# A change to a kernel

A Trainium2 kernel in Tile for eight cores. Each change is traced through the code before it is run; then its result is given, and at the end why.

## The inputs

From the reference program:

~~~python
D_MODEL = 1024
BATCH = 1
SEQ = 512
DEPTH = 1
ML_HEADS = 4
ML_HEAD_DIM = 128
ML_WIDTH = ML_HEADS * ML_HEAD_DIM
ML_CHUNK = 64
CONV_WIDTH = 4
AT_HEADS = 8
AT_HEAD_DIM = 64
AT_WIDTH = AT_HEADS * AT_HEAD_DIM
MIX_WIDTH = ML_WIDTH + AT_WIDTH
MOBA_BLOCK = 256
MOBA_TOPK = 3
MOBA_QCHUNK = 64
EPS = 1e-6
PROJ_SIZES = (2 * ML_WIDTH, ML_WIDTH, ML_WIDTH, ML_WIDTH, ML_HEADS, ML_HEADS, AT_WIDTH, AT_WIDTH, AT_WIDTH, AT_WIDTH)
PROJ_WIDTH = 4 * ML_WIDTH + ML_WIDTH + 2 * ML_HEADS + 4 * AT_WIDTH
kernel_name = 'hybrid_mlstm_moba_alibi'
_drawn_inputs = setup_float32
def setup_float32(seed: int = 0) -> dict:
    key = jax.random.key(0)
    ks = jax.random.split(key, 12)
    f32 = jnp.float32
    x = jax.random.normal(ks[0], (BATCH, SEQ, D_MODEL), f32)
    norm_w = 1.0 + 0.05 * jax.random.normal(ks[1], (DEPTH, D_MODEL), f32)
    w_in = jax.random.normal(ks[2], (DEPTH, D_MODEL, PROJ_WIDTH), f32) * D_MODEL ** -0.5
    b_igate = 0.1 * jax.random.normal(ks[3], (DEPTH, ML_HEADS), f32)
    b_fgate = jnp.linspace(3.0, 6.0, ML_HEADS, dtype=f32)[None, :] + 0.1 * jax.random.normal(ks[4], (DEPTH, ML_HEADS), f32)
    conv_w = jax.random.normal(ks[5], (DEPTH, CONV_WIDTH, 2 * ML_WIDTH), f32) * CONV_WIDTH ** -0.5
    conv_b = 0.02 * jax.random.normal(ks[6], (DEPTH, 2 * ML_WIDTH), f32)
    mlstm_norm_w = 1.0 + 0.05 * jax.random.normal(ks[7], (DEPTH, ML_WIDTH), f32)
    q_norm_w = 1.0 + 0.05 * jax.random.normal(ks[8], (DEPTH, AT_HEAD_DIM), f32)
    k_norm_w = 1.0 + 0.05 * jax.random.normal(ks[9], (DEPTH, AT_HEAD_DIM), f32)
    w_out = jax.random.normal(ks[10], (DEPTH, MIX_WIDTH, D_MODEL), f32) * MIX_WIDTH ** -0.5
    return {'x': x, 'norm_w': norm_w, 'w_in': w_in, 'b_igate': b_igate, 'b_fgate': b_fgate,
            'conv_w': conv_w, 'conv_b': conv_b, 'mlstm_norm_w': mlstm_norm_w,
            'q_norm_w': q_norm_w, 'k_norm_w': k_norm_w, 'w_out': w_out}
def setup_float32(seed=0):
    import zlib
    import numpy as np
    out = dict(_drawn_inputs(seed))
    spreads = {}
    factors = {'b_igate': 200.0, 'conv_b': 7.187, 'mlstm_norm_w': 3.007, 'q_norm_w': 8.0, 'k_norm_w': 8.0}
    for name, (base, spread) in spreads.items():
        noise = np.random.default_rng([zlib.crc32(name.encode()), seed]).standard_normal(out[name].shape)
        drawn = base * np.exp(spread * noise) if base else spread * noise
        out[name] = __import__('jax').numpy.asarray(drawn.astype(out[name].dtype))
    for name, factor in factors.items():
        out[name] = (out[name] * factor).astype(out[name].dtype)
    return out
def setup_inputs():
    return {k: jnp.asarray(v).astype(jnp.bfloat16) for k, v in setup_float32(0).items()}
~~~

## The kernel

This version passes the check below.

~~~python
import concourse.bass as bass
from concourse import mybir
from concourse.replica_groups import get_cc_xor_peer_info
BF = mybir.dt.bfloat16
F32 = mybir.dt.float32
OP = mybir.AluOpType
AF = mybir.ActivationFunctionType
ET = mybir.EngineType
NEG = -1e30
EPS = 1e-6
LNEXP = "natural_log_exp_and_others"
EXPTANH = "exp_and_others"
def input_shard_spec():
    return {}
def _bc(col, n):
    return col.unsqueeze(2).broadcast_to([128, col.shape[1], n])
class _Arm:
    def __init__(self, tc, sb, ps, C, ins, pid):
        self.tc, self.nc, self.sb, self.psp, self.C, self.ins, self.pid = tc, tc.nc, sb, ps, C, ins, pid
    def ps(self, shape, dt, name):
        return self.psp.tile(shape, dt, name=name, tag="b", bufs=6)
    def t(self, shape, dt, name):
        return self.sb.tile(shape, dt, name=name)
    def warm(self, n, w=512):
        for _ in range(n):
            self.nc.tensor.matmul(self.C["pw"][:, 0:w], self.C["ones"][:], self.C["wz"][:, 0:w], start=True, stop=True)
    def level(self, n):
        for _ in range(n):
            self.nc.vector.memset(self.C["junk"][:], 0.0)
    def cols(self, rows, n, name):
        nc = self.nc
        pv = self.ps([128, n], BF, "p" + name)
        nc.tensor.transpose(pv[:], rows[0:n, :], self.C["ident"][0:n, 0:n])
        c = self.t([128, n], F32, name)
        nc.vector.tensor_copy(c[:], pv[:])
        return c
    def front(self):
        nc, C, xt = self.nc, self.C, self.C["xt"]
        xT = self.xT = self.t([128, 8, 512], BF, "xT")
        ss = self.ss = self.t([128, 4], F32, "ss")
        ja = self.t([128, 1024], BF, "ja")
        jd = self.t([128, 1024], BF, "jd")
        self.warm(3)
        nw = self.cols(C["rows"], 8, "nwc")
        def square(i, eng):
            if eng == 0:
                nc.scalar.activation(ja[:], xt[:, i, :], AF.Square, accum_out=ss[:, i:i + 1])
            else:
                nc.vector.tensor_tensor_reduce(jd[:], xt[:, i, :], xt[:, i, :], 1.0, 0.0, OP.mult, OP.add, ss[:, i:i + 1])
        square(0, 0)
        square(1, 1)
        for hf in range(2):
            pts = [self.ps([128, 4, 256], BF, f"pt{hf}{b}") for b in range(2)]
            blocks = [(pts[k % 2][:, k // 2, :], k % 2) for k in range(8)]
            for u in range(2):
                for k in (range(8) if u == 0 else (0, 2, 4, 6, 1, 3, 5, 7)):
                    nc.tensor.transpose(blocks[k][0][:, u * 128:(u + 1) * 128], xt[:, 2 * hf + u, k * 128:(k + 1) * 128], C["ident"][:])
            for k in range(8):
                dst, (src, eng) = xT[:, k, hf * 256:(hf + 1) * 256], blocks[k]
                if eng == 0:
                    nc.scalar.mul(dst, src, nw[:, k:k + 1])
                else:
                    nc.vector.tensor_scalar_mul(dst, src, nw[:, k:k + 1])
        self.warm(2)
        square(2, 0)
        square(3, 1)
        L = self.t([128, 4], F32, "L")
        rs = self.rs = self.t([128, 4], F32, "rs")
        nc.scalar.activation(L[:], ss[:], AF.Ln, bias=C["eps"][:], scale=1.0 / 1024)
        nc.scalar.activation(rs[:], L[:], AF.Exp, scale=-0.5)
    def halve(self):
        hrs = self.t([128, 4], F32, "hrs")
        self.nc.gpsimd.tensor_scalar_mul(hrs[:], self.rs[:], 0.5)
        return hrs
    def arm(self, sb, pid):
        self.sb, self.pid = sb, pid
        return self
    def proj_cm(self, w, name, p=None, step=512):
        p = self.ps([128, 512], F32, name) if p is None else p
        for a in range(0, 512, step):
            for k in range(8):
                self.nc.tensor.matmul(p[:, a:a + step], w[:, k, :], self.xT[:, k, a:a + step], start=(k == 0), stop=(k == 7))
        return p
    def proj_tm(self, w, i, n, name, p=None):
        p = self.ps([128, n], F32, name)[:] if p is None else p
        for k in range(8):
            self.nc.tensor.matmul(p, self.xT[:, k, i * 128:(i + 1) * 128], w[:, k, :], start=(k == 0), stop=(k == 7))
        return p
    def finish(self, y, i, scale, eng):
        nc = self.nc
        pt = self.ps([128, 128], BF, "pty")
        nc.tensor.transpose(pt[:], y, self.C["ident"][:])
        dst = self.C["send"][:, i // 2, i % 2, :, :]
        src = pt[:].unsqueeze(1).broadcast_to([128, 4, 128])
        if eng == 0:
            nc.scalar.mul(dst, src, scale)
        else:
            nc.vector.tensor_scalar_mul(dst, src, scale)
def _mlstm(A, load_wout):
    tc, nc, C, ins, pid = A.tc, A.nc, A.C, A.ins, A.pid
    w_in = ins["w_in"]
    def sect(off):
        return w_in[0, :, bass.ds(pid * 128 + off, 128)].rearrange("(k p) c -> p k c", p=128)
    wv = A.t([128, 8, 136], BF, "wv")
    wq = A.t([128, 8, 128], BF, "wq")
    wk = A.t([128, 8, 128], BF, "wk")
    woz = A.t([128, 8, 256], BF, "woz")
    cb = A.t([1, 2, 128], BF, "cb")
    gb = A.t([128, 8], BF, "gb")
    rows = A.t([8, 128], BF, "rowsm")
    nwm = A.t([128, 1], BF, "nwm")
    for u in range(0, 8, 4):
        nc.sync.dma_start(out=wq[:, u:u + 4, :], in_=sect(0)[:, u:u + 4, :])
    nc.sync.dma_start(out=rows[0:8, :], in_=ins["conv_w"][0].rearrange("t (a c) -> a t c", a=2)[:, :, bass.ds(pid * 128, 128)])
    nc.sync.dma_start(out=wk[:], in_=sect(512))
    nc.sync.dma_start(out=wv[:, :, 0:128], in_=sect(1024))
    nc.sync.dma_start(out=wv[:, :, 128:136], in_=w_in[0, :, 2560:2568].rearrange("(k p) c -> p k c", p=128))
    nc.sync.dma_start(out=gb[:, 0:4], in_=ins["b_igate"][0:1, :].broadcast_to([128, 4]))
    nc.sync.dma_start(out=gb[:, 4:8], in_=ins["b_fgate"][0:1, :].broadcast_to([128, 4]))
    nc.sync.dma_start(out=cb[:], in_=ins["conv_b"][0:1, :].rearrange("o (h c) -> o h c", h=2)[:, :, bass.ds(pid * 128, 128)])
    nc.sync.dma_start(out=nwm[:], in_=ins["mlstm_norm_w"][0, bass.ds(pid * 128, 128)].rearrange("(p o) -> p o", o=1))
    nc.sync.dma_start(out=woz[:, :, 0:128], in_=sect(1536))
    nc.sync.dma_start(out=woz[:, :, 128:256], in_=sect(2048))
    load_wout(0, pid)
    ident, ones, identF, onesF, trilF, zer = (C[n] for n in ("ident", "ones", "identF", "onesF", "trilF", "zer"))
    vb = A.t([128, 4, 129], BF, "vb")
    nc.gpsimd.memset(vb[:, :, 128:129], 1.0)
    xps = [A.t([128, 516], BF, f"xp{n}") for n in range(2)]
    for n in range(2):
        nc.gpsimd.memset(xps[n][:, 0:4], 0.0)
    rs = A.rs
    wq4 = A.t([128, 1], F32, "wq4")
    dg = A.t([128, 8, 128], BF, "dg")
    pq = A.proj_cm(wq, "pq", C["pf0"], 256)
    cols = A.cols(rows, 8, "mc")
    for n in range(8):
        nc.gpsimd.tensor_scalar_mul(dg[:, n, :], ident[:], cols[:, n:n + 1])
    hrs = A.halve()
    nc.gpsimd.tensor_scalar_mul(wq4[:], nwm[:], 0.25)
    dgR = A.t([128, 2, 4, 128], BF, "dgR")
    nc.vector.tensor_mul(dgR[:, 0], ident[:].unsqueeze(1).broadcast_to([128, 4, 128]), _bc(rs[:], 128))
    def rest(i):
        nc.vector.scalar_tensor_tensor(dgR[:, 1, i, :], ident[:], rs[:, i:i + 1], dgR[:, 0, i, :], OP.mult, OP.subtract)
    for i in range(4):
        rest(i)
    pk = A.proj_cm(wk, "pk")
    g = A.t([128, 2, 4], F32, "g")
    gbd = gb[:].rearrange("p (a b) -> p a b", a=2)[:, :, bass.ds(pid, 1)].rearrange("p a b -> p (a b)")
    nf = A.t([128, 4], F32, "nf")
    gi, gf = g[:, 0, :], g[:, 1, :]
    for i in range(4):
        pv = A.proj_tm(wv, i, 136, "pvt")
        gd = pv[:, 128:136].rearrange("p (a b) -> p a b", a=2)[:, :, bass.ds(pid, 1)].rearrange("p a b -> p (a b)")
        nc.vector.scalar_tensor_tensor(g[:, :, i], gd, rs[:, i:i + 1], gbd, OP.mult, OP.add)
        if i == 3:
            nc.vector.scalar_tensor_tensor(nf[:], gf, -1.0, gf, OP.mult, OP.max)
            nc.scalar.activation(nf[:], nf[:], AF.Exp, scale=-1.0)
            nc.scalar.activation(nf[:], nf[:], AF.Ln, bias=1.0)
        else:
            nc.scalar.mul(vb[:, i, 0:128], pv[:, 0:128], rs[:, i:i + 1])
        if i == 0:
            pR = A.ps([128, 512], F32, "pR")
            for u in range(2):
                nc.tensor.matmul(pR[:], ones[:], dgR[:, u].rearrange("p a b -> p (a b)"), start=(u == 0), stop=(u == 1))
            rsb = A.t([128, 512], F32, "rsb")
            nc.scalar.copy(rsb[:], pR[:])
        elif i < 3:
            nc.vector.tensor_mul(xps[i - 1][:, 4:516], (pq if i == 1 else pk)[:], rsb[:])
    lf = A.t([128, 4], F32, "lf")
    nc.vector.scalar_tensor_tensor(lf[:], gf, 0.0, nf[:], OP.min, OP.subtract)
    lc = A.t([128, 4], F32, "lc")
    nc.vector.tensor_tensor_scan(lc[:], lf[:], zer[:, 0:4], 0.0, OP.add, OP.add)
    nc.scalar.mul(vb[:, 3, 0:128], pv[:, 0:128], rs[:, 3:4])
    nc.scalar.preload_act_table_set(EXPTANH)
    bc = A.t([128, 4], F32, "bc")
    ac = A.t([128, 4], F32, "ac")
    dgA = A.t([128, 4, 128], BF, "dgA")
    def cumsum():
        pb = A.ps([128, 4], F32, "pb")
        nc.tensor.matmul(pb[:], trilF[:], lf[:], start=True, stop=False)
        nc.tensor.matmul(pb[:], onesF[:], lc[:], start=False, stop=True)
        nc.vector.tensor_copy(bc[:], pb[:])
        nc.vector.tensor_sub(ac[:], gi, bc[:])
        nc.vector.tensor_mul(dgA[:], ident[:].unsqueeze(1).broadcast_to([128, 4, 128]), _bc(ac[:], 128))
    W = [A.t([128, 512 - 128 * j], F32, f"W{j}") for j in range(4)]
    def weights(j):
        nc.scalar.activation(W[j][:], M[:, 128 * j:512], AF.Exp, bias=ac[:, j:j + 1], scale=-1.0)
        nc.gpsimd.affine_select(W[j][:, 0:128], W[j][:, 0:128], pattern=[[1, 128]], compare_op=OP.is_ge, fill=0.0, base=0, channel_multiplier=-1)
    def conv(n, between=None):
        pc = A.ps([128, 512], F32, f"pc{n}")
        nc.tensor.matmul(pc[:], cb[:, n, :], C["orow"][:], start=True, stop=False)
        for t in range(4):
            if t == 1 and between:
                between()
            nc.tensor.matmul(pc[:], dg[:, 4 * n + t, :], xps[n][:, 1 + t:513 + t], start=False, stop=(t == 3))
        e = A.t([128, 512], F32, f"e{n}")
        nc.scalar.activation(e[:], pc[:], AF.Tanh, scale=0.5)
        s = A.t([128, 512], BF, f"s{n}")
        def silu():
            nc.vector.scalar_tensor_tensor(s[:], e[:], 1.0, pc[:], OP.add, OP.mult)
            return s
        return silu
    E = A.t([128, 4], F32, "E")
    M = A.t([128, 512], BF, "M")
    qc = conv(0)
    kc1 = conv(1, cumsum)
    qT = qc()
    pA = A.ps([128, 512], F32, "pA")
    nc.tensor.matmul(pA[:], ones[:], dgA[:].rearrange("p a b -> p (a b)"), start=True, stop=True)
    nc.vector.tensor_tensor_scan(M[:], pA[:], zer[:], 0.0, OP.max, OP.max)
    kT = kc1()
    def floor():
        for j in range(4):
            nc.tensor.matmul(C["pw"][:, j:j + 1], M[0:1, 128 * j:128 * j + 128], ones[0:1, 0:1], start=True, stop=True)
        nc.vector.tensor_add(E[:], C["pw"][:, 0:4], bc[:])
    th = A.t([128, 4, 256], F32, "th")
    zs = A.t([128, 4, 128], F32, "zs")
    hs = A.t([128, 4, 128], F32, "hs")
    pz = []
    def gates(i):
        if i < 2:
            p = A.ps([128, 256], F32, "poz")[:]
        else:
            p = C["pf0"][:, (i - 2) * 256:(i - 1) * 256]
        A.proj_tm(woz, i, 256, "poz", p)
        nc.scalar.activation(th[:, i, :], p, AF.Tanh, scale=hrs[:, i:i + 1])
        pz.append(p)
    def silu(i):
        nc.vector.scalar_tensor_tensor(zs[:, i, :], th[:, i, 128:256], 1.0, pz[i][:, 128:256], OP.add, OP.mult)
    P, pS = [], []
    def score(j):
        n = 512 - 128 * j
        p = A.ps([128, 512], F32, f"pS{j}")
        nc.tensor.matmul(p[:, 0:n], kT[:, 128 * j:128 * j + 128], qT[:, 128 * j:512], start=True, stop=True)
        pS.append(p)
        P.append(A.t([128, n], BF, f"P{j}"))
    def decay(j, a, b):
        nc.vector.scalar_tensor_tensor(P[j][:, a:b], pS[j][:, a:b], 0.25 * 128 ** -0.5, W[j][:, a:b], OP.mult, OP.mult)
    pns = []
    def context(h):
        pn = A.ps([128, 2, 129], F32, f"pn{h}")
        for i in range(2 * h, 2 * h + 2):
            for j in range(i + 1):
                nc.tensor.matmul(pn[:, i % 2, :], P[j][:, 128 * (i - j):128 * (i - j) + 128], vb[:, j, :], start=(j == 0), stop=(j == i))
        pns.append(pn)
    d = A.t([128, 4], F32, "d")
    s2 = A.t([128, 4], F32, "s2")
    r = A.t([128, 4], F32, "r")
    sl = [slice(0, 2), slice(2, 4)]
    def head(h):
        nc.vector.scalar_tensor_tensor(hs[:, sl[h], :], th[:, sl[h], 0:128], 1.0, pns[h][:, :, 0:128], OP.add, OP.mult)
    def norm(h):
        den = pns[h][:, :, 128:129].rearrange("p a b -> p (a b)")
        nc.vector.scalar_tensor_tensor(d[:, sl[h]], den, -1.0, E[:, sl[h]], OP.mult, OP.max)
        sq = A.t([128, 2, 128], F32, f"sq{h}")
        nc.vector.tensor_tensor_reduce(sq[:, 0, :], hs[:, 2 * h, :], hs[:, 2 * h, :], 1.0 / 512, 0.0, OP.mult, OP.add, s2[:, 2 * h:2 * h + 1])
        nc.vector.tensor_max(d[:, sl[h]], d[:, sl[h]], den)
        nc.vector.tensor_tensor_reduce(sq[:, 1, :], hs[:, 2 * h + 1, :], hs[:, 2 * h + 1, :], 1.0 / 512, 0.0, OP.mult, OP.add, s2[:, 2 * h + 1:2 * h + 2])
        nc.vector.scalar_tensor_tensor(d[:, sl[h]], d[:, sl[h]], EPS, d[:, sl[h]], OP.mult, OP.mult)
        nc.vector.tensor_add(s2[:, sl[h]], s2[:, sl[h]], d[:, sl[h]])
        nc.gpsimd.tensor_tensor(out=r[:, sl[h]], in0=s2[:, sl[h]], in1=C["nhalf"][:], op=OP.pow)
        nc.gpsimd.tensor_mul(r[:, sl[h]], r[:, sl[h]], rs[:, sl[h]])
    def scaled(i):
        y = A.t([128, 128], BF, f"y{i}")
        nc.vector.scalar_tensor_tensor(y[:], hs[:, i, :], r[:, i:i + 1], zs[:, i, :], OP.mult, OP.mult)
        return y
    weights(0)
    weights(1)
    gates(0)
    gates(1)
    floor()
    weights(2)
    weights(3)
    nc.scalar.activation(E[:], E[:], AF.Exp, scale=-1.0)
    nc.gpsimd.tensor_scalar_min(E[:], E[:], 1e18)
    for j in range(4):
        score(j)
    gates(2)
    decay(0, 0, 256)
    decay(1, 0, 384)
    silu(0)
    silu(1)
    context(0)
    decay(0, 256, 512)
    decay(2, 0, 256)
    head(0)
    norm(0)
    decay(3, 0, 128)
    gates(3)
    context(1)
    ys = [scaled(0), scaled(1)]
    A.finish(ys[0][:], 0, wq4[:], 1)
    A.finish(ys[1][:], 1, wq4[:], 1)
    head(1)
    norm(1)
    silu(2)
    silu(3)
    ys += [scaled(2), scaled(3)]
    A.warm(2)
    A.finish(ys[2][:], 2, wq4[:], 0)
    A.finish(ys[3][:], 3, wq4[:], 1)
def _attn(A, load_wout):
    tc, nc, C, ins, pid = A.tc, A.nc, A.C, A.ins, A.pid
    w_in = ins["w_in"]
    def sect(off):
        return w_in[0, :, bass.ds(pid * 128 + (off - 512), 128)].rearrange("(k p) c -> p k c", p=128)
    wt = {n: A.t([128, 8, 128], BF, "aw" + n) for n in "qk"}
    wvz = A.t([128, 8, 256], BF, "awvz")
    rows = A.t([2, 128], BF, "rowsa")
    for u in range(0, 8, 4):
        nc.sync.dma_start(out=wt["q"][:, u:u + 4, :], in_=sect(2568)[:, u:u + 4, :])
    nc.sync.dma_start(out=wt["k"][:], in_=sect(3080))
    for u in range(2):
        nc.sync.dma_start(out=rows[0:1, u * 64:u * 64 + 64], in_=ins["q_norm_w"][0:1, :])
        nc.sync.dma_start(out=rows[1:2, u * 64:u * 64 + 64], in_=ins["k_norm_w"][0:1, :])
    nc.sync.dma_start(out=wvz[:, :, 0:128], in_=sect(3592))
    nc.sync.dma_start(out=wvz[:, :, 128:256], in_=sect(4104))
    load_wout(1, pid - 4)
    ident, ones = C["ident"], C["ones"]
    slope = A.t([128, 8], F32, "slope")
    for hd in range(8):
        nc.gpsimd.memset(slope[:, hd:hd + 1], 2.0 ** -(hd + 1))
    sl = slope[:, bass.ds(pid * 2 - 8, 2)]
    half = A.t([128, 2], F32, "half")
    nc.gpsimd.memset(half[:], 0.0)
    nc.gpsimd.memset(half[0:64, 0:1], 1.0)
    nc.gpsimd.memset(half[64:128, 1:2], 1.0)
    blk = A.t([128, 128], BF, "blk")
    nc.gpsimd.memset(blk[:], 0.0)
    nc.gpsimd.memset(blk[0:64, 0:64], 1.0 / 64)
    nc.gpsimd.memset(blk[64:128, 64:128], 1.0 / 64)
    va = A.t([128, 4, 2, 65], BF, "va")
    nc.gpsimd.memset(va[:, :, :, 64:65], 1.0)
    kr = A.t([128, 512], F32, "kr")
    nc.gpsimd.iota(kr[:], pattern=[[1, 512]], base=0, channel_multiplier=0, allow_small_or_imprecise_dtypes=True)
    kc = A.t([128, 4], F32, "kc")
    nc.gpsimd.iota(kc[:], pattern=[[128, 4]], base=0, channel_multiplier=1, allow_small_or_imprecise_dtypes=True)
    sls = A.t([128, 2], F32, "sls")
    nc.gpsimd.tensor_copy(sls[:], sl)
    al, bk = [], []
    for hd in range(2):
        a = A.t([128, 512], F32, f"al{hd}")
        nc.gpsimd.tensor_scalar_mul(a[:], kr[:], sls[:, hd:hd + 1])
        al.append(a)
        b = A.t([128, 4], F32, f"bk{hd}")
        nc.gpsimd.tensor_scalar_mul(b[:], kc[:], sls[:, hd:hd + 1])
        bk.append(b)
    rs = A.rs
    hrs = A.halve()
    em = A.t([128, 4], F32, "em")
    nc.vector.tensor_scalar(em[:], A.ss[:], EPS / 1024, EPS * EPS, OP.mult, OP.add)
    dE = A.t([128, 4, 128], BF, "dE")
    for i in range(4):
        nc.vector.tensor_scalar_mul(dE[:, i, :], ident[:], em[:, i:i + 1])
    nident = A.t([128, 128], BF, "nident")
    nc.gpsimd.tensor_scalar_mul(nident[:], ident[:], -1.0)
    qz = A.t([128, 2, 512], BF, "qz")
    kT = A.t([128, 512], BF, "kTa")
    zs = []
    def square(n, p):
        s = A.t([128, 512], BF, "sq" + n)
        nc.scalar.activation(s[:], p[:], AF.Square)
        return s
    def value(i):
        p = A.proj_tm(wvz, i, 256, "apv")
        src = p[:, 0:128].rearrange("p (a b) -> p a b", a=2)
        if i == 0:
            nc.vector.tensor_scalar_mul(va[:, i, :, 0:64], src, rs[:, i:i + 1])
        else:
            nc.scalar.mul(va[:, i, :, 0:64], src, rs[:, i:i + 1])
        t = A.t([128, 128], F32, f"ath{i}")
        z = A.t([128, 128], F32, f"azs{i}")
        def gate():
            nc.scalar.activation(t[:], p[:, 128:256], AF.Tanh, scale=hrs[:, i:i + 1])
            return close
        def close():
            nc.vector.scalar_tensor_tensor(z[:], t[:], 1.0, p[:, 128:256], OP.add, OP.mult)
            nc.gpsimd.tensor_scalar_mul(z[:], z[:], hrs[:, i:i + 1])
        zs.append(z)
        return gate
    pq = A.proj_cm(wt["q"], "apq", C["pf0"], 256)
    sq = square("q", pq)
    cols = A.cols(rows, 2, "ac2")
    A.level(17)
    wc = A.t([128, 1], F32, "wc")
    nc.gpsimd.tensor_scalar(wc[:], cols[:, 0:1], cols[:, 1:2], 0.125, OP.mult, OP.mult)
    nc.gpsimd.tensor_scalar_mul(half[:], half[:], wc[:])
    pk = A.proj_cm(wt["k"], "apk")
    sk = square("k", pk)
    mx = A.t([128, 2, 4], F32, "mx")
    dm = A.t([128, 2, 4, 128], BF, "dm")
    junk2 = A.t([128, 512], BF, "junk2")
    Ps = {}
    def rowmax(hd, i):
        n = 128 * (i + 1)
        pS = A.ps([128, 512], F32, "pSa")
        nc.tensor.matmul(pS[:, 0:n], qz[:, hd, 128 * i:n], kT[:, 0:n], start=True, stop=False)
        nc.tensor.matmul(pS[:, n - 128:n], ident[:], C["maskQ"][:], start=False, stop=True)
        nc.vector.tensor_tensor_reduce(junk2[:, 0:n], pS[:, 0:n], al[hd][:, 0:n], 1.0, -3e38, OP.add, OP.max, mx[:, hd, i:i + 1])
    def diag(hd):
        for i in range(4):
            nc.scalar.mul(dm[:, hd, i, :], nident[:], mx[:, hd, i:i + 1])
    def scaled(hd):
        nc.vector.scalar_tensor_tensor(qz[:, hd, :], pq[:], half[:, hd:hd + 1], rq[:], OP.mult, OP.mult)
    def sums(n, s):
        pss = A.ps([128, 512], F32, "pss" + n)
        nc.tensor.matmul(pss[:], ones[:], dE[:].rearrange("p a b -> p (a b)"), start=True, stop=False)
        nc.tensor.matmul(pss[:], blk[:], s[:], start=False, stop=True)
        r = A.t([128, 512], F32, "r" + n)
        nc.scalar.activation(r[:], pss[:], AF.Ln)
        nc.scalar.activation(r[:], r[:], AF.Exp, scale=-0.5)
        return r
    rq = sums("q", sq)
    rk = sums("k", sk)
    nc.scalar.preload_act_table_set(EXPTANH)
    scaled(0)
    nc.vector.tensor_mul(kT[:], pk[:], rk[:])
    g0 = value(0)
    g1 = value(1)
    z0 = g0()
    z1 = g1()
    rowmax(0, 0)
    rowmax(0, 1)
    scaled(1)
    rowmax(0, 2)
    rowmax(0, 3)
    z0()
    diag(0)
    g2 = value(2)
    z1()
    rowmax(1, 0)
    rowmax(1, 1)
    z2 = g2()
    rowmax(1, 2)
    rowmax(1, 3)
    z2()
    diag(1)
    def probs(hd, j):
        n = 512 - 128 * j
        pT = A.ps([128, 512], F32, "pTa")
        nc.tensor.matmul(pT[:, 0:n], kT[:, 128 * j:128 * j + 128], qz[:, hd, 128 * j:512], start=True, stop=False)
        nc.tensor.matmul(pT[:, 0:128], ident[:], C["maskT"][:], start=False, stop=False)
        nc.tensor.matmul(pT[:, 0:n], ones[:], dm[:, hd, j:4, :].rearrange("p a b -> p (a b)"), start=False, stop=True)
        pe = A.t([128, n], BF, f"pe{hd}{j}")
        nc.scalar.activation(pe[:], pT[:, 0:n], AF.Exp, bias=bk[hd][:, j:j + 1])
        Ps[hd, j] = pe
    def context(i):
        po = A.ps([128, 2, 65], F32, "apo")
        for hd in range(2):
            for j in range(i + 1):
                nc.tensor.matmul(po[:, hd, :], Ps[hd, j][:, 128 * (i - j):128 * (i - j) + 128], va[:, j, hd, :], start=(j == 0), stop=(j == i))
        rc = A.t([128, 2], F32, f"rc{i}")
        nc.vector.reciprocal(rc[:], po[:, :, 64:65].rearrange("p a b -> p (a b)"))
        y = A.t([128, 128], BF, f"ay{i}")
        for hd in range(2):
            nc.vector.scalar_tensor_tensor(y[:, hd * 64:hd * 64 + 64], po[:, hd, 0:64], rc[:, hd:hd + 1], zs[i][:, hd * 64:hd * 64 + 64], OP.mult, OP.mult)
        return y
    def leave(i, y):
        A.finish(y[:], i, 1.0, int(i < 3))
    probs(0, 0)
    probs(0, 1)
    g3 = value(3)
    z3 = g3()
    z3()
    probs(1, 0)
    probs(1, 1)
    probs(0, 2)
    y0 = context(0)
    probs(0, 3)
    y1 = context(1)
    leave(0, y0)
    probs(1, 2)
    leave(1, y1)
    probs(1, 3)
    y2 = context(2)
    y3 = context(3)
    A.warm(2)
    leave(2, y2)
    A.warm(2)
    leave(3, y3)
    A.warm(1)
def kernel(tc, ins, outs):
    nc = tc.nc
    x, out = ins["x"], outs[0]
    grp = [list(range(8))]
    engines = {ET.PE, ET.Activation, ET.DVE, ET.Pool}
    with tc.sbuf_pool(name="main", bufs=1) as pool, tc.psum_pool(name="pf", bufs=1) as pfp, tc.psum_pool(name="pm", bufs=1) as pm:
        C = {}
        xt = C["xt"] = pool.tile([128, 4, 1024], BF, name="xt")
        for i in range(4):
            nc.sync.dma_start(out=xt[:, i, :], in_=x[0, i * 128:(i + 1) * 128, :])
        rows = C["rows"] = pool.tile([8, 128], BF, name="rows")
        nc.scalar.dma_start(out=rows[:], in_=ins["norm_w"][0, :].rearrange("(r c) -> r c", c=128))
        nc.scalar.preload_act_table_set(LNEXP)
        send = C["send"] = pool.tile([128, 2, 2, 4, 128], BF, name="send")
        recv = pool.tile([128, 2, 8, 128], BF, name="recv")
        full = pool.tile([128, 2, 2, 4, 256], BF, name="full")
        xres = pool.tile([128, 2, 256], BF, name="xres")
        wout = pool.tile([128, 8, 256], BF, name="wout")
        pf = [pfp.tile([128, 512], F32, name=f"pf{u}") for u in range(2)]
        C["pf0"], C["pw"] = pf[0], pf[1]
        C["junk"] = pool.tile([1, 1], F32, name="junk")
        staged = pool.tile([128, 256], BF, name="staged")
        def const(name, shape, dt):
            C[name] = pool.tile(shape, dt, name=name)
            return C[name]
        ones = const("ones", [128, 128], BF)
        nc.vector.memset(ones[:], 1.0)
        wz = const("wz", [128, 512], BF)
        nc.vector.memset(wz[:], 0.0)
        onesF = const("onesF", [128, 128], F32)
        nc.vector.memset(onesF[:], 1.0)
        identF = const("identF", [128, 128], F32)
        nc.gpsimd.affine_select(identF[:], onesF[:], pattern=[[1, 128]], compare_op=OP.is_equal, fill=0.0, base=0, channel_multiplier=-1)
        zer = const("zer", [128, 512], F32)
        nc.vector.memset(zer[:], 0.0)
        eps = const("eps", [128, 1], F32)
        nc.vector.memset(eps[:], EPS)
        nhalf = const("nhalf", [128, 2], F32)
        nc.vector.memset(nhalf[:], -0.5)
        ident = const("ident", [128, 128], BF)
        nc.vector.tensor_copy(ident[:], identF[:])
        orow = const("orow", [1, 512], BF)
        nc.vector.memset(orow[:], 1.0)
        trilF = const("trilF", [128, 128], F32)
        nc.gpsimd.affine_select(trilF[:], zer[:, 0:128], pattern=[[1, 128]], compare_op=OP.is_ge, fill=-1.0, base=0, channel_multiplier=-1)
        maskT = const("maskT", [128, 128], BF)
        nc.gpsimd.affine_select(maskT[:], zer[:, 0:128], pattern=[[1, 128]], compare_op=OP.is_ge, fill=NEG, base=0, channel_multiplier=-1)
        maskQ = const("maskQ", [128, 128], BF)
        nc.gpsimd.affine_select(maskQ[:], zer[:, 0:128], pattern=[[-1, 128]], compare_op=OP.is_ge, fill=NEG, base=0, channel_multiplier=1)
        def load_wout(t, q):
            nc.sync.dma_start(out=wout[:], in_=ins["w_out"][0, :, bass.ds(q * 256, 256)].rearrange("(r p) c -> p r c", p=128))
            xv = xt[:].rearrange("p (h t) c -> t p h c", t=2)
            nc.gpsimd.tensor_copy(xres[:], xv[t][:, :, bass.ds(q * 256, 256)])
        probe = pool.tile([128, 8, 8], BF, name="probe")
        with tc.collective(replica_groups=grp, shared_outs=[recv[:, 0], recv[:, 1], full[:], probe[:]], sems=11) as cc:
            s_y, s_o, s_p = cc.sems[0:4], cc.sems[4:8], cc.sems[8:9]
            s_l = cc.sems[9:11]
            def first():
                cc.remote_dma_broadcast_einops(probe[:], wz[:, 0:8], remote_sem=s_p[0], repeat="R p c -> S p R c")
            def post(h):
                for arm in tc.SwitchCoreId([ET.Pool], n=128):
                    inc = cc.remote_dma_broadcast_einops(recv[:, h], send[:, h].rearrange("p t q c -> p (t q) c"), remote_sem=s_y[2 * h + arm.logical % 8 // 4], rearrange="R p S c -> S p R c", local_sem=s_l[h])
                    assert inc == 16
            incs = {}
            first()
            with tc.manual_schedule(engines=engines):
                pid = nc.partition_id()
                A = _Arm(tc, pool, pm, C, ins, pid)
                A.front()
            with tc.If(pid < 4) as cmp:
                with tc.sbuf_pool(name="sm", bufs=1) as sb:
                    with tc.manual_schedule(engines=engines):
                        _mlstm(A.arm(sb, nc.s_assert_within(pid, 0, 3)), load_wout)
            with cmp.Else():
                with tc.sbuf_pool(name="sa", bufs=1) as sb:
                    with tc.manual_schedule(engines=engines):
                        _attn(A.arm(sb, nc.s_assert_within(pid, 4, 7)), load_wout)
            post(0)
            post(1)
            with tc.manual_schedule(engines=engines):
                def product(h, role):
                    cc.wait_inc(s_y[2 * h + role], 8, acquire=[recv[:, h, 4 * role:4 * role + 4]])
                    for r in range(4 * role, 4 * role + 4):
                        nc.tensor.matmul(pf[h][:, 0:256], recv[:, h, r, :], wout[:, r, :], start=False, stop=(r == 3))
                for h in range(2):
                    nc.tensor.matmul(pf[h][:, 0:256], ident[:], xres[:, h, :], start=True, stop=False)
                    product(h, 1)
                    product(h, 0)
                    mine = full[:, h, 0, 0, :]
                    if h == 0:
                        nc.vector.tensor_copy(mine, pf[h][:, 0:256])
                    else:
                        nc.scalar.copy(mine, pf[h][:, 0:256])
                    for arm in tc.SwitchCoreId([ET.Pool], n=128):
                        rank = arm.logical % 8
                        if rank == 0:
                            continue
                        to = get_cc_xor_peer_info(arm.logical, rank)
                        if h == 0 and rank >= 4:
                            nc.gpsimd.tensor_copy(staged[:], mine)
                        cc.remote_dma(full[:, h, rank // 4, rank % 4, :], staged[:] if h == 0 and rank >= 4 else mine, remote_sem=s_o[2 * h + rank // 4], pid=to.peer_pid, routing_id=to.peer_routing_id, dma_engine_mask=to.peer_dma_mask)
                        incs[rank] = bin(to.peer_dma_mask).count("1")
            for h in range(2):
                cc.wait_inc(s_l[h], nc.gpsimd.remote_dma_broadcast_local_sem_inc, acquire_for_writing=[send[:, h]], block_collective=True)
            cc.wait_inc(s_p[0], 16, acquire=[probe[:]])
            ov = out[0, :, :].rearrange("(h t p) c -> h t p c", p=128, h=2)
            with tc.If(pid == 0):
                for h in range(2):
                    for t in range(2):
                        cc.wait_inc(s_o[2 * h + t], sum(incs[r] for r in range(4 * t + (t == 0), 4 * t + 4)), acquire=[full[:, h, t]])
                        nc.sync.dma_start(out=ov[h, t], in_=full[:, h, t].rearrange("p q c -> p (q c)"))
~~~

## The check

Each version is built for the chip and then run in the instruction-level simulator with its race detector on. The run must end, and the outputs must be finite and agree with the reference within bounds. A version can fail by a data race, a semaphore race, a deadlock, NaN or inf, wrong values, a read of memory that it has not written, or a refusal by the build. The simulator fills memory that was never written with NaN and refuses most reads of bytes that still belong to an earlier tile. Tile gives a tile its slot at its first write; tiles of one tag take their slots in the order in which the code first writes them, while other ready work may be reordered; a deadlock over slots is found when the kernel is built.

## Change 1, to the kernel above

~~~diff
--- before.py
+++ after.py
@@ -227,6 +227,7 @@
         pz.append(p)
     def silu(i):
         nc.vector.scalar_tensor_tensor(zs[:, i, :], th[:, i, 128:256], 1.0, pz[i][:, 128:256], OP.add, OP.mult)
+        nc.gpsimd.tensor_scalar_mul(zs[:, i, :], zs[:, i, :], rs[:, i:i + 1])
     P, pS = [], []
     def score(j):
         n = 512 - 128 * j
@@ -259,7 +260,6 @@
         nc.vector.scalar_tensor_tensor(d[:, sl[h]], d[:, sl[h]], EPS, d[:, sl[h]], OP.mult, OP.mult)
         nc.vector.tensor_add(s2[:, sl[h]], s2[:, sl[h]], d[:, sl[h]])
         nc.gpsimd.tensor_tensor(out=r[:, sl[h]], in0=s2[:, sl[h]], in1=C["nhalf"][:], op=OP.pow)
-        nc.gpsimd.tensor_mul(r[:, sl[h]], r[:, sl[h]], rs[:, sl[h]])
     def scaled(i):
         y = A.t([128, 128], BF, f"y{i}")
         nc.vector.scalar_tensor_tensor(y[:], hs[:, i, :], r[:, i:i + 1], zs[:, i, :], OP.mult, OP.mult)
@@ -282,19 +282,19 @@
     silu(1)
     context(0)
     decay(0, 256, 512)
+    head(0)
     decay(2, 0, 256)
-    head(0)
     norm(0)
     decay(3, 0, 128)
     gates(3)
     context(1)
+    silu(2)
+    silu(3)
+    head(1)
+    norm(1)
     ys = [scaled(0), scaled(1)]
     A.finish(ys[0][:], 0, wq4[:], 1)
     A.finish(ys[1][:], 1, wq4[:], 1)
-    head(1)
-    norm(1)
-    silu(2)
-    silu(3)
     ys += [scaled(2), scaled(3)]
     A.warm(2)
     A.finish(ys[2][:], 2, wq4[:], 0)
@@ -356,7 +356,7 @@
     nc.gpsimd.tensor_scalar_mul(nident[:], ident[:], -1.0)
     qz = A.t([128, 2, 512], BF, "qz")
     kT = A.t([128, 512], BF, "kTa")
-    zs = []
+    zs = A.t([128, 4, 128], F32, "azs")
     def square(n, p):
         s = A.t([128, 512], BF, "sq" + n)
         nc.scalar.activation(s[:], p[:], AF.Square)
@@ -364,19 +364,16 @@
     def value(i):
         p = A.proj_tm(wvz, i, 256, "apv")
         src = p[:, 0:128].rearrange("p (a b) -> p a b", a=2)
-        if i == 0:
-            nc.vector.tensor_scalar_mul(va[:, i, :, 0:64], src, rs[:, i:i + 1])
-        else:
-            nc.scalar.mul(va[:, i, :, 0:64], src, rs[:, i:i + 1])
         t = A.t([128, 128], F32, f"ath{i}")
-        z = A.t([128, 128], F32, f"azs{i}")
         def gate():
+            if i < 3:
+                nc.scalar.mul(va[:, i, :, 0:64], src, rs[:, i:i + 1])
             nc.scalar.activation(t[:], p[:, 128:256], AF.Tanh, scale=hrs[:, i:i + 1])
             return close
         def close():
-            nc.vector.scalar_tensor_tensor(z[:], t[:], 1.0, p[:, 128:256], OP.add, OP.mult)
-            nc.gpsimd.tensor_scalar_mul(z[:], z[:], hrs[:, i:i + 1])
-        zs.append(z)
+            if i == 3:
+                nc.vector.tensor_scalar_mul(va[:, i, :, 0:64], src, rs[:, i:i + 1])
+            nc.vector.scalar_tensor_tensor(zs[:, i, :], t[:], 1.0, p[:, 128:256], OP.add, OP.mult)
         return gate
     pq = A.proj_cm(wt["q"], "apq", C["pf0"], 256)
     sq = square("q", pq)
@@ -397,9 +394,11 @@
         nc.tensor.matmul(pS[:, 0:n], qz[:, hd, 128 * i:n], kT[:, 0:n], start=True, stop=False)
         nc.tensor.matmul(pS[:, n - 128:n], ident[:], C["maskQ"][:], start=False, stop=True)
         nc.vector.tensor_tensor_reduce(junk2[:, 0:n], pS[:, 0:n], al[hd][:, 0:n], 1.0, -3e38, OP.add, OP.max, mx[:, hd, i:i + 1])
-    def diag(hd):
-        for i in range(4):
+    def diag(hd, i, eng):
+        if eng == 0:
             nc.scalar.mul(dm[:, hd, i, :], nident[:], mx[:, hd, i:i + 1])
+        else:
+            nc.gpsimd.tensor_scalar_mul(dm[:, hd, i, :], nident[:], mx[:, hd, i:i + 1])
     def scaled(hd):
         nc.vector.scalar_tensor_tensor(qz[:, hd, :], pq[:], half[:, hd:hd + 1], rq[:], OP.mult, OP.mult)
     def sums(n, s):
@@ -419,22 +418,6 @@
     g1 = value(1)
     z0 = g0()
     z1 = g1()
-    rowmax(0, 0)
-    rowmax(0, 1)
-    scaled(1)
-    rowmax(0, 2)
-    rowmax(0, 3)
-    z0()
-    diag(0)
-    g2 = value(2)
-    z1()
-    rowmax(1, 0)
-    rowmax(1, 1)
-    z2 = g2()
-    rowmax(1, 2)
-    rowmax(1, 3)
-    z2()
-    diag(1)
     def probs(hd, j):
         n = 512 - 128 * j
         pT = A.ps([128, 512], F32, "pTa")
@@ -444,41 +427,60 @@
         pe = A.t([128, n], BF, f"pe{hd}{j}")
         nc.scalar.activation(pe[:], pT[:, 0:n], AF.Exp, bias=bk[hd][:, j:j + 1])
         Ps[hd, j] = pe
-    def context(i):
-        po = A.ps([128, 2, 65], F32, "apo")
-        for hd in range(2):
-            for j in range(i + 1):
-                nc.tensor.matmul(po[:, hd, :], Ps[hd, j][:, 128 * (i - j):128 * (i - j) + 128], va[:, j, hd, :], start=(j == 0), stop=(j == i))
-        rc = A.t([128, 2], F32, f"rc{i}")
-        nc.vector.reciprocal(rc[:], po[:, :, 64:65].rearrange("p a b -> p (a b)"))
-        y = A.t([128, 128], BF, f"ay{i}")
-        for hd in range(2):
-            nc.vector.scalar_tensor_tensor(y[:, hd * 64:hd * 64 + 64], po[:, hd, 0:64], rc[:, hd:hd + 1], zs[i][:, hd * 64:hd * 64 + 64], OP.mult, OP.mult)
-        return y
-    def leave(i, y):
-        A.finish(y[:], i, 1.0, int(i < 3))
+    def context(h):
+        po = A.ps([128, 2, 2, 65], F32, "apo")
+        for i in range(2 * h, 2 * h + 2):
+            for hd in range(2):
+                for j in range(i + 1):
+                    nc.tensor.matmul(po[:, i % 2, hd, :], Ps[hd, j][:, 128 * (i - j):128 * (i - j) + 128], va[:, j, hd, :], start=(j == 0), stop=(j == i))
+        t = A.t([128, 4, 64], F32, f"at{h}")
+        for u in range(2):
+            i = 2 * h + u
+            nc.vector.scalar_tensor_tensor(t[:, 2 * u:2 * u + 2, :], po[:, u, :, 0:64], hrs[:, i:i + 1], zs[:, i, :].rearrange("p (a b) -> p a b", a=2), OP.mult, OP.mult)
+        rc = A.t([128, 4], F32, f"rc{h}")
+        nc.vector.reciprocal(rc[:], po[:, :, :, 64:65].rearrange("p a b c -> p (a b c)"))
+        y = A.t([128, 4, 64], BF, f"ay{h}")
+        nc.vector.tensor_mul(y[:], t[:], _bc(rc[:], 64))
+        return [y[:, 2 * u:2 * u + 2, :].rearrange("p a b -> p (a b)") for u in range(2)]
+    rowmax(0, 0)
+    rowmax(0, 1)
+    diag(0, 0, 0)
+    diag(0, 1, 0)
+    scaled(1)
+    rowmax(0, 2)
+    rowmax(0, 3)
+    z0()
+    diag(0, 2, 0)
+    diag(0, 3, 0)
+    g2 = value(2)
+    z1()
+    rowmax(1, 0)
+    rowmax(1, 1)
+    z2 = g2()
+    diag(1, 0, 1)
+    diag(1, 1, 1)
     probs(0, 0)
+    rowmax(1, 2)
+    diag(1, 2, 1)
     probs(0, 1)
+    rowmax(1, 3)
+    z2()
+    probs(0, 2)
     g3 = value(3)
+    probs(0, 3)
     z3 = g3()
+    diag(1, 3, 0)
     z3()
     probs(1, 0)
     probs(1, 1)
-    probs(0, 2)
-    y0 = context(0)
-    probs(0, 3)
-    y1 = context(1)
-    leave(0, y0)
+    ys = context(0)
     probs(1, 2)
-    leave(1, y1)
     probs(1, 3)
-    y2 = context(2)
-    y3 = context(3)
-    A.warm(2)
-    leave(2, y2)
-    A.warm(2)
-    leave(3, y3)
-    A.warm(1)
+    A.finish(ys[0], 0, 1.0, 1)
+    A.finish(ys[1], 1, 1.0, 1)
+    ys = context(1)
+    A.finish(ys[0], 2, 1.0, 0)
+    A.finish(ys[1], 3, 1.0, 1)
 def kernel(tc, ins, outs):
     nc = tc.nc
     x, out = ins["x"], outs[0]
~~~

### Trace

1. Hunks in order.
 - `silu(i)` gains a Pool multiply of `zs[:, i, :]` by `rs`.
 - `norm` loses the Pool multiply of `r` by `rs`.
 - `head(0)` moves ahead of `decay(2, 0, 256)`. `silu(2)`, `silu(3)`, `head(1)`, `norm(1)` move ahead of `scaled(0)`.
 - `_attn`: `zs` becomes one [128,4,128] F32 tile. The `va` scaling moves into `gate()` (i<3, ScalarE) or `close()` (i=3, VectorE). `close()` drops the `hrs` multiply.
 - `diag` takes one index and an engine.
 - `context(h)` handles two row blocks in one PSUM tile [128,2,2,65], with new SBUF tiles `at{h}`, `rc{h}`, `ay{h}`.
 - The tail is reordered, `warm` calls go, and tag "b" (6 slots) sees a new tile order.

2. mLSTM algebra. Before: y = hs · (r·rs) · zs. After: y = hs · r · (zs·rs). Each `scaled(i)` reads `zs[:, i, :]`; `silu(0..3)` all stand before the first `scaled` that uses them, and the Pool multiply is inside `silu`. The factor is applied exactly once per i. `rs[:, i:i+1]` is [128,1] F32 and both tensors are in SBUF, so Pool never meets PSUM. The values are unchanged up to rounding.

3. Can Pool and VectorE block each other there? Pool order: E min, zs0, zs1, pow(0), zs2, zs3, pow(1). VectorE order: silu0, silu1, decay(0,256..), head0, decay2, norm0, decay3, silu2, silu3, head1, norm1, scaled0. pow(0) waits for norm0; zs2 waits for silu2; scaled0 waits for pow(0) and zs0. Every wait points to earlier program text, so there is no cycle.

4. Does moving `head(0)` ahead of `decay(2)` starve PE? `head(0)` needs pn0, whose matmuls read P0[0:256] and P1[0:128], written by `decay(0, 0, 256)` and `decay(1, 0, 384)`, both earlier. `context(1)` needs P2 and P3 and comes after `decay(2)` and `decay(3)` in the text. P0[256:512] is written by `decay(0, 256, 512)`, still before `context(1)`.

5. mLSTM slots. After the four scores, live tiles are poz0, poz1, pS0..pS3: six. pn0 needs one freed; `silu(0)` and `silu(1)` stand before `context(0)` and free both poz slots. pn1 can use the other. `pty` comes after decays and, now, after `head(1)`/`norm(1)`, so fewer tiles are held than before. `silu(2)` and `silu(3)` read pf0 halves written by `gates(2)` and `gates(3)`, both earlier. The second group's start there clears bits, not the data of the first group, which is complete.

6. Attention values. Before: z = (tanh+1)·p·hrs, y = po·rc·z. After: t = po·hrs·zs, y = t·rc. Index check for h=1, u=1: i=3, `hrs[:, 3:4]`, `zs[:, 3, :]` viewed as [128,2,64], `po[:, 1, :, 0:64]` is [128,2,64], `t[:, 2:4, :]` is [128,2,64]. rc has order (u, hd), four columns; t's second axis is 2u+hd; `_bc(rc[:], 64)` is [128,4,64]. They match.

7. Is the reciprocal view legal? `po[:, :, :, 64:65]` has steps 130 and 65 with counts 2 and 2, plus a size-1 dim. 130 = 2·65, so it merges into four elements of step 65. PSUM is read as fp32 by VectorE. The STT has one PSUM tensor and one SBUF tensor, within the limit of one PSUM tensor input.

8. PSUM tile: 2·2·65 = 260 fp32 = 1040 bytes, one bank. Four groups run (u0,hd0), (u0,hd1), (u1,hd0), (u1,hd1). The Trainium skill says a first matmul clears the bits over the whole bank, not the data, and only an open group is hurt by that. Here each group closes at `stop=(j == i)` before the next starts, and TensorE writes land in issue order. No partial sum is lost.

9. Who writes `va` before it is read? va[0], va[1] in `g0()`, `g1()`; va[2] in `g2()`; va[3] in `z3()`. `context(0)` reads j = 0, 1; `context(1)` reads j = 0..3. All writers precede. Column 64 is still the memset. `zs` blocks are written by `z0()`..`z3()`, all before `context(0)`.

10. `diag` coverage: head 0 gets i = 0,1,2,3 on ScalarE before `probs(0, 0)`, which reads `dm[:, 0, 0:4, :]`. Head 1 gets 0, 1, 2 on Pool and 3 on ScalarE before `probs(1, 0)`. Each follows its `rowmax`: (1,0),(1,1) after both row maxima; (1,2) after `rowmax(1, 2)`; (1,3) after `rowmax(1, 3)`. Pool operands `nident`, `mx`, `dm` are SBUF. `scaled(1)` still precedes `rowmax(1, 0)`.

11. Attention slots, tag "b", in first-write order: apk, pssq, pssk, apv0, apv1, pS00..pS03, apv2, pS10, pS11, pT00, pS12, pT01, pS13, pT02, apv3, pT03, pT10, pT11, apo0, pT12, pT13, pty, pty, apo1, pty, pty.
 At pS03, tiles unreleased by earlier text are apv0 and apv1 only. At pT00: apv2. At pS13: apv2. At pT03: apv3, since `z2()` released apv2. At the first pty: apo0's readers are all inside `context(0)`, and pT12, pT13 were read by their exps. Two long-lived tiles at most against six slots.

12. Queue order across engines. ScalarE: va0, tanh0, va1, tanh1, diag00..03, va2, tanh2, exp00, exp01, exp02, exp03, tanh3, diag13, exp10... VectorE: rowmax00, 01, scaled1, rowmax02, 03, z0, z1, rowmax10, 11, 12, 13, z2, z3. Suspicion: could diag13 sit behind exp02 whose PE work needs diag13? `probs(0, 2)` reads only `dm[:, 0, 2:4, :]`, so no. tanh3 needs apv3, which PE issues before pT03. No cycle.

13. Two engines on one bank: p in `value` is read by ScalarE then VectorE, and VectorE reads the new va[3] in `close()` after tanh3; Tile serialises same-bank pairs of different engines. The dropped `warm` calls only wrote pf[1], which `_attn` never reads and the output product restarts with `start=True`.

14. Space: `azs` stays 2048 bytes per partition in total, `at0`/`at1` add 2048, `ay` stays 1024; growth is about 2 KiB. `finish` gets APs in `_attn` and `ys[0][:]` in `_mlstm`; send blocks 0..3 are each written once. Waits and semaphores are not touched.

15. Weighing: no fault found. The riskiest new access is the four-group `po` bank with its merged stride read; `stop=(j == i)` before each next `start` closes it. The forecast is a pass, with residual doubt over slot release timing.

Verdict before the run: it passes the check (chance of passing: 90 in 100).

### Result

The version passed the check.

## Why change 1 passed

A near version read memory that it had not written, or went out of bounds:

~~~text
concourse.bass_interp.WorkerFailure: Worker process crashed during simulation: 5 (exit code 1), 6 (exit code 1), 7 (exit code 1), 8 (exit code 1)
Worker 5 raised RuntimeError: Attempt to read data for sbuf tensor mx_683 (id: 111) accessed memory that's uninitialized
(The other workers' errors are in this exception's `raised`, and on stderr.)
~~~

From that version to this one:

~~~diff
--- before.py
+++ after.py
@@ -458,8 +458,9 @@
     rowmax(1, 1)
     z2 = g2()
-    for i in range(3):
-        diag(1, i, 1)
+    diag(1, 0, 1)
+    diag(1, 1, 1)
     probs(0, 0)
     rowmax(1, 2)
+    diag(1, 2, 1)
     probs(0, 1)
     rowmax(1, 3)
~~~

The riskiest place is the per-index `diag` for head 1. Each call reads one column, `mx[:, hd, i:i + 1]`, whose only writer is the `tensor_tensor_reduce` in `rowmax(hd, i)`. The change threads these calls between the row maxima, so each must stand after its own `rowmax` in the text. Here `diag(1, 0, 1)` and `diag(1, 1, 1)` follow `rowmax(1, 1)`, `diag(1, 2, 1)` follows `rowmax(1, 2)`, and `diag(1, 3, 0)` follows `rowmax(1, 3)`.

The near version ran `for i in range(3): diag(1, i, 1)` before `rowmax(1, 2)`. Its third trip reads `mx[:, 1, 2:3]`, which nothing had yet written. Tile makes a read wait only for writers already recorded, so no wait could be drawn to the later `rowmax`. The printed message names the tile, `mx_683`, as uninitialized but not the instruction; in the printed code that Pool multiply is the only read of `mx` that stands ahead of its writer. Only worker 5's text is printed; workers 5 to 8 are likely the four cores that take the `_attn` arm.

Moving that one call below `rowmax(1, 2)` is the whole difference. `dm` is complete in time too: all four head 1 calls precede `probs(1, 0)`, which reads `dm[:, 1, 0:4, :]`. The rule comes from the code's order, and the message confirms it.

On a chip. No chip run of this version is shown, and a pass in the simulator leaves that open.

The trace in hindsight. Step 10 decided it: it matched every `diag` call to its own `rowmax`, including "(1,2) after `rowmax(1, 2)`", the exact order the near version broke. No step's conclusion is false, but step 13 misspeaks where it says that VectorE "reads the new va[3]": `close()` reads `p` and writes `va[:, 3, :, 0:64]`, which leaves its point about the bank standing. The recounts hold: 260 fp32 or 1040 bytes for `apo`, steps 130 and 65 in the reciprocal view, 2048 added bytes for `at0` and `at1`. The closing weighing called the four-group `po` bank the riskiest access, though the near run broke at `mx`; step 10 had closed that place as well. The doubt left open, slot release timing of tag "b", is settled by the build and run: no deadlock arose. No step rested on left-out lines.

To carry over. When a loop over a row-maximum tile is split into single calls and interleaved with the reductions that fill it, match each call's column index to the reduction that writes that column and check that it stands earlier in the text.
